# A change to a kernel

A Trainium2 kernel in raw Bass. Each change is traced through the code before it is run; then its result is given, and at the end why.

## The inputs

From the reference program:

~~~python
D_MODEL = 1024
BATCH = 1
SEQ = 2048
DEPTH = 1
DEC_BATCH = 8
DEC_SEQ = 1
PAST_LEN = 2048
PAGE_SIZE = 128
HEAD_DIM_A = 64
N_HEADS_A = D_MODEL // 128
N_KV_A = N_HEADS_A // 4
GROUP_A = N_HEADS_A // N_KV_A
WIDTH_A = N_HEADS_A * HEAD_DIM_A
WINDOW = 128
BLOCK_Q = 128
ROT_DIM = HEAD_DIM_A // 4
ROPE_THETA = 500000.0
HEAD_DIM_B = 128
N_HEADS_B = D_MODEL // 256
WIDTH_B = N_HEADS_B * HEAD_DIM_B
CHUNK_B = 64
EPS = 1e-6
PROJ_SIZES = [WIDTH_A, N_KV_A * HEAD_DIM_A, N_KV_A * HEAD_DIM_A, WIDTH_A,
              WIDTH_B, WIDTH_B, WIDTH_B, WIDTH_B]
D_IN = sum(PROJ_SIZES)
SPLIT_POINTS = [int(s) for s in np.cumsum(PROJ_SIZES)[:-1]]
kernel_name = 'hybrid_swa_sink_hgrn2_gated_merge_adaln_step'
_drawn_inputs = setup_inputs
def setup_inputs(seed: int = 0) -> dict:
    key = jax.random.key(seed)
    ks = jax.random.split(key, 24)
    f32 = jnp.float32
    nrm = lambda k, shape, s: jax.random.normal(k, shape, f32) * s
    D = D_MODEL
    return {
        'x_prompt': nrm(ks[0], (BATCH, SEQ, D), 1.0),
        'x_sample': nrm(ks[1], (DEC_BATCH, DEC_SEQ, D), 1.0),
        'cache_win_k': nrm(ks[2], (DEPTH, DEC_BATCH, WINDOW, N_KV_A, HEAD_DIM_A), 1.0),
        'cache_win_v': nrm(ks[3], (DEPTH, DEC_BATCH, WINDOW, N_KV_A, HEAD_DIM_A), 1.0),
        'state_hgrn': nrm(ks[4], (DEPTH, DEC_BATCH, N_HEADS_B, HEAD_DIM_B, HEAD_DIM_B), 0.3),
        'c_prompt': nrm(ks[5], (BATCH, D), 1.0),
        'c_sample': nrm(ks[6], (DEC_BATCH, D), 1.0),
        'w_ada': nrm(ks[7], (DEPTH, D, 3 * D), 0.5 * D ** -0.5),
        'b_ada': nrm(ks[8], (DEPTH, 3 * D), 0.02),
        'norm_g': 1.0 + nrm(ks[9], (DEPTH, D), 0.05),
        'w_in': nrm(ks[10], (DEPTH, D, D_IN), D ** -0.5),
        'q_norm_g': 1.0 + nrm(ks[11], (DEPTH, HEAD_DIM_A), 0.05),
        'k_norm_g': 1.0 + nrm(ks[12], (DEPTH, HEAD_DIM_A), 0.05),
        'sinks': nrm(ks[13], (DEPTH, N_HEADS_A), 0.5),
        'lb_logits': nrm(ks[14], (DEPTH + 1, WIDTH_B), 0.5),
        'o_norm_g': 1.0 + nrm(ks[15], (DEPTH, HEAD_DIM_B), 0.05),
        'w_merge': nrm(ks[16], (DEPTH, D, 2 * D), D ** -0.5),
        'b_merge': nrm(ks[17], (DEPTH, 2 * D), 0.1),
        'w_proj_a': nrm(ks[18], (DEPTH, WIDTH_A, D), WIDTH_A ** -0.5),
        'w_proj_b': nrm(ks[19], (DEPTH, WIDTH_B, D), WIDTH_B ** -0.5),
        'w_out': nrm(ks[20], (DEPTH, D, D), D ** -0.5),
    }
def setup_inputs(seed=0):
    import zlib
    import numpy as np
    out = dict(_drawn_inputs(seed))
    spreads = {}
    factors = {'q_norm_g': 27.185, 'sinks': 200.0, 'o_norm_g': 5.297, 'b_merge': 6.126}
    for name, (base, spread) in spreads.items():
        noise = np.random.default_rng([zlib.crc32(name.encode()), seed]).standard_normal(out[name].shape)
        drawn = base * np.exp(spread * noise) if base else spread * noise
        out[name] = __import__('jax').numpy.asarray(drawn.astype(out[name].dtype))
    for name, factor in factors.items():
        out[name] = (out[name] * factor).astype(out[name].dtype)
    return out
~~~

## The kernel

This version passes the check below. Parts that the changes do not touch are left out, as marked.

~~~python
import numpy as np
import concourse.bass as bass
from concourse import mybir
from contextlib import ExitStack
F32, F32R, I32, U8 = mybir.dt.float32, mybir.dt.float32r, mybir.dt.int32, mybir.dt.uint8
ALU, ACT, AX = mybir.AluOpType, mybir.ActivationFunctionType, mybir.AxisListType
D, SEQ, NS = 1024, 2048, 8
TB, NIT = 512, 4
P, KT, NT = 128, D // 128, TB // 128
HB = 4
DH, G, M4 = 64, 2, 4
EPS = 1e-6
NEG = -1e30
C_QA, C_KA, C_VA, C_ZA, C_QB, C_FB, C_IB, C_ZB = 0, 512, 640, 768, 1280, 1792, 2304, 2816
V_ADA, V_NG, V_BM, V_LB0, V_LB1, V_OG, NV = 0, 24, 32, 48, 52, 56, 57
def _merges():
    out = [(c, j) for j in range(4) for c in ("ga", "gb")]
    for j in range(8):
        out += [("pa", j), ("pb", j)] + ([("ga", j + 2), ("gb", j + 2)] if 1 < j < 6 else [])
    return out
UNITS = ([("B", t) for t in range(NT)] + [("A", t) for t in range(NT)] + [("za", m) for m in range(4)]
         + [("f", h) for h in range(4)] + [("qb", h) for h in range(4)] + [("ib", t) for t in range(NT)] + [("zb", h) for h in range(4)]
         + _merges()
         + [(o, t) for o in ("o0", "o1", "o2") for t in range(NT)])
NU = len(UNITS)
UIX = {u: n for n, u in enumerate(UNITS)}
OUT_COLS = {"o0": (0, 3), "o1": (3, 3), "o2": (6, 2)}
BLOCKS = ([("q", 3), ("k", 0), ("v", 0)] + [("q", m) for m in range(3)] + [("za", m) for m in range(4)]
          + [("f", h) for h in range(4)] + [("qb", h) for h in range(4)] + [("ib", h) for h in range(4)]
          + [("zb", h) for h in range(4)] + [u for u in _merges() if u[0] != "pb"]
          + [("out", j) for j in range(8)])
NB = len(BLOCKS)
BIX = {u: n for n, u in enumerate(BLOCKS)}
NSLOT, NRAW = 6, 3
SLOT = [n % NSLOT for n in range(22)] + [4, 5, 0, 1]
SLOT[18:22] = [0, 1, 2, 3]
SLOT += [(3 + n) % NSLOT for n in range(24)] + [3, 4, 5, 0, 1, 2, 3, 4]
def unit_blocks(u):
    kind, j = UNITS[u]
    if kind == "A":
        return [BIX[("q", m)] for m in range(3)]
    if kind == "B":
        return [BIX[("q", 3)], BIX[("k", 0)], BIX[("v", 0)]]
    if kind == "ib":
        return [BIX[("ib", h)] for h in range(4)]
    if kind in OUT_COLS:
        c, n = OUT_COLS[kind]
        return [BIX[("out", c + i)] for i in range(n)]
    return [BIX[("pa" if kind == "pb" else kind, j)]]
FIRST_UNIT, FINAL_UNIT = {}, {}
for _u in range(NU):
    for _b in unit_blocks(_u):
        FIRST_UNIT.setdefault(_b, _u)
        FINAL_UNIT[_b] = _u
GROUPS = {0: [["q3", "k0", "v0"], ["q0", "q1", "q2"], ["za0", "za1", "za2", "za3"], ["f0", "f1", "f2", "f3"],
              ["qb0", "qb1", "qb2", "qb3"], ["ib0", "ib1", "ib2", "ib3"], ["zb0", "zb1", "zb2", "zb3"],
              ["ga0", "gb0", "ga1", "gb1"], ["ga2", "gb2", "ga3", "gb3"], ["ga4", "gb4", "ga5", "gb5"],
              ["ga6", "gb6", "ga7", "gb7"]],
          1: [["pa0", "pa1"], ["pa2", "pa3"], ["pa4", "pa5"], ["pa6", "pa7"],
              ["out0", "out1", "out2", "out3"], ["out4", "out5", "out6", "out7"]]}
GROUPS = {it: [[BIX[(n[:-1], int(n[-1]))] for n in g] for g in gs] for it, gs in GROUPS.items()}
EARLY = {BIX[n]: v for n, v in {("q", 3): .5, ("k", 0): .5, ("v", 0): 1, ("q", 0): 2, ("q", 1): 2.5,
                                ("q", 2): 3}.items()}
OUT_AT = (56.5, 57.5, 58, 59.5, 60.5, 61.5, 64.5, 65.5)
SPOT, HOLDER, ATTACH, BURST_AT = [], [], {}, {}
COST = {"A": 3, "B": 3, "pa": 2, "pb": 2, "o0": 3, "o1": 3, "o2": 2}
BEGIN = [0]
for _u in range(NIT * NU):
    BEGIN.append(BEGIN[-1] + COST.get(UNITS[_u % NU][0], 4))
IDEAL, _due = [0] * (NIT * NB), []
for _n in reversed(range(NIT * NB)):
    _t = BEGIN[NU * (_n // NB) + FIRST_UNIT[_n % NB]] - 7
    _due.append(min([_t] + [_t_ - 2.75 for _t_ in _due[-1:]]))
    IDEAL[_n] = max([_u for _u in range(NIT * NU) if BEGIN[_u + 1] <= _due[-1]] + [0])
_holder, _prev = {}, -1
for _n in range(NIT * NB):
    _it, _b = divmod(_n, NB)
    kind, j = BLOCKS[_b]
    _spot = max([SPOT[-1] if SPOT else -1, _n - NRAW if _n < 8 else -1, _holder.get(SLOT[_b], -1),
                 int(IDEAL[_n]) if _n >= 8 else -1])
    if _n - NRAW in BURST_AT and _n >= 8:
        _spot = max(_spot, int(BURST_AT[_n - NRAW] + .5))
    assert _spot < _it * NU + FIRST_UNIT[_b], (_n, _spot)
    SPOT.append(_spot)
    HOLDER.append(_holder.get(SLOT[_b], -1))
    ATTACH.setdefault(_spot, []).append(_n)
    _holder[SLOT[_b]] = _it * NU + FINAL_UNIT[_b]
    if (_n, _b) in [(_n, b) for g in GROUPS.get(_it, []) for b in g]:
        _prev = max(_prev + .5, _spot + 1, NU + 29.5 if _it else 0)
        if _n in EARLY:
            _prev = EARLY[_n]
        if kind == "out":
            _prev = NU + OUT_AT[j]
        BURST_AT[_n] = _prev
        assert kind in ("q", "k", "v", "out") or _prev < _it * NU + FIRST_UNIT[_b] + (1 if _n in EARLY else 0), (_n, _prev)
SIDE, USES, BANK, PARTS = {}, {b: [] for b in ("XA", "XB", "XC", "XD")}, {}, {}
def put(it, u, hf, task, a, bank=None, key=None):
    SIDE.setdefault((it, u, hf), []).append((task, a, bank, key or (it, task, a)))
for _t in range(NT):
    BANK[(-1, "xT", _t)] = "XB" if _t % 2 else "XA"
    USES[BANK[(-1, "xT", _t)]].append((-1, "xT", _t))
SAMPLE_SLOT = {}
S_AT = (18, 20, 23, 26, 28, 31, 33, 36, 38)
def at_half(it, n, *rest):
    put(it, n // 2, n % 2, *rest)
put(0, 0, 0, "xturn", 3)
for it in range(NIT):
# ... lines 108 to 120 left out
    for _t in range(NT):
# ... lines 122 to 126 left out
    for _n in range(9):
        if _n >= 1:
            at_half(it, S_AT[_n], "PT", _n - 1, "XB")
        if _n < 8:
            at_half(it, S_AT[_n], "S", _n, "XA")
        if _n >= 1:
            at_half(it, S_AT[_n] + 1, "PV", _n - 1, "XB")
        if _n < 8:
            at_half(it, S_AT[_n] + 1, "norm", _n)
    put(it, 20, 0, "dg", 0, "XA")
    for _l in range(7):
        at_half(it, 42 + 2 * _l, "level", _l, "XA" if _l % 2 else "XB")
    for _t in range(NT):
        put(it, 28 + _t, 0, "KT", _t, "XC")
        put(it, 28 + _t, 1, "o", _t, "XB")
        put(it, 28 + _t, 1, "st", _t, "XA")
    put(it, 32, 0, "onorm", 0)
    for _t in range(NT):
        at_half(it, 67 + _t, "yT", _t, "XB" if _t % 2 else "XA")
    if it < NIT - 1:
        for _n, _t in enumerate((2, 3, 0, 1)):
            put(it, (40, 41, 46, 47)[_n], 1, "xst", _t)
        put(it, 50, 1, "rstd", 0)
        for _t in range(NT):
            put(it, (55, 56, 63, 65)[_t], 1, "sx_", _t)
            put(it, (60, 61, 64, 66)[_t], 1, "xT", _t, "XB" if _t % 2 else "XA")
            put(it, (61, 63, 65, 67)[_t], 0, "hh", _t)
    if it == 0:
        for _n in range(11):
            _s = SAMPLE_SLOT[(0, _n)] + 1
            put(0, int(_s), int(2 * _s) % 2, "sy" if _n in (0, 1, 5) else "sx", _n, "XC")
        put(0, 33, 0, "sQ", 0, "XC")
        for _r in range(2):
            _u = (43, 52)[_r]
            put(0, _u, 0, "sT", _r, "XC"), put(0, _u + 1, 1, "sS", _r, "XC"), put(0, _u + 3, 0, "snorm", _r)
            put(0, _u + 4, 1, "sP", _r, "XC"), put(0, _u + 6, 0, "sO", _r, "XC")
    if it == 1:
        for _b in range(NS):
            at_half(1, _b + 1, "vB", _b, "XD")
            at_half(1, _b + 2, "so", _b, "XC", (1, "so", 0))
        put(1, 6, 0, "soss", 0, "XC")
        for _n in range(6):
            _s = SAMPLE_SLOT[(1, _n)] + 1
            put(1, int(_s), int(2 * _s) % 2, "sx", _n, "XC")
            if _n >= 4:
                _s += 1 + (_n == 4)
                put(1, int(_s), int(2 * _s) % 2, "sOT", _n - 4, "XC")
for it in range(NIT):
    for u in range(NU):
        for hf in (0, 1):
            for _task, _a, _bank, _key in SIDE.get((it, u, hf), []):
                if _bank:
                    if _key not in BANK:
                        BANK[_key] = _bank
                        USES[_bank].append(_key)
                    PARTS.setdefault(_key, []).append((_task, _a))
USE = {key: n for b in USES for n, key in enumerate(USES[b])}
TH = {(c, j): j for c in ("za", "f", "zb") for j in range(4)}
TH.update({(c, j): (4, 6, 0, 2, 0, 2, 0, 2)[j] + (c == "gb") for j in range(8) for c in ("ga", "gb")})
TH_PREV, _last = {}, {}
for _it in range(NIT):
    for _u in UNITS:
        if _u in TH:
# ... lines 190 to 192 left out
SEMS = (["D0_full", "D1_full", "D0_free", "D1_free"] + [f"X{c}_{w}" for c in "ABCD" for w in ("full", "free")]
# ... lines 194 to 201 left out
class Eng:
    def __init__(self, eng, own, sems):
        self.e, self.own, self.sems = eng, own, sems
        self.n, self.seen, self.at = {}, {}, None
    def wait_ge(self, name, n):
        if n > self.seen.get(name, 0):
            self.e.wait_ge(self.sems[name], n)
            self.seen[name] = n
    def done(self, ins, name=None, at=None, by=1):
        name = name or self.own
        self.n[name] = self.n.get(name, 0) + by
        ins.then_inc(self.sems[name], by)
        self.at = (name, at or self.n[name])
    def settle(self):
        self.wait_ge(*self.at)
    def unit_full(self, it, u):
        self.wait_ge(f"D{u % 2}_full", (it * NU + u) // 2 + 1)
    def unit_left(self, it, kind, j):
        u = UIX[(kind, j)]
        self.wait_ge(f"D{u % 2}_free", (it * NU + u) // 2 + 1)
    def leave(self, ins, it, u):
        self.done(ins, f"D{u % 2}_free", (it * NU + u) // 2 + 1)
    def full(self, *key):
        self.wait_ge(f"{BANK[key]}_full", USE[key] + 1)
    def freed(self, *key):
        self.wait_ge(f"{BANK[key]}_free", USE[key] + 1)
    def free(self, ins, *key):
        self.done(ins, f"{BANK[key]}_free", USE[key] + 1)
def build(nc, A, O):
    ctx = ExitStack()
    with ctx:
        def sb(name, shape, dt=F32):
            return ctx.enter_context(nc.sbuf_tensor(name, shape, dt))
# ... lines 235 to 250 left out
        state = sb("state", [P, HB, P])
        kT = sb("kT", [P, P + TB])
        vtok = sb("vtok", [P, NT + 1, P])
        kbuf = sb("kbuf", [P, NT, 2 * DH])
        h_hi, h_lo = sb("h_hi_t", [P, KT, TB], F32R), sb("h_lo_t", [P, KT, TB], F32R)
        w_raw = sb("w_raw", [P, NRAW, KT, P])
        w_hi, w_lo = sb("w_hi_t", [P, NSLOT, KT, P], F32R), sb("w_lo_t", [P, NSLOT, KT, P], F32R)
        R1 = sb("x_or_AT", [P, 2048])
        x_t = R1[:, :].rearrange("p (s n) -> p s n", s=2)
        AT = R1[:, :].rearrange("p (h n) -> p h n", h=HB)
        grow = R1[:, 0:D]
        first = ExitStack()
        R2 = first.enter_context(nc.sbuf_tensor("p_or_hf", [P, 1024], F32))
        first.close()
        esel_t = sb("esel_t", [P, 1024], F32R)
        p_t = R2[:, :].rearrange("p (m n) -> p m n", m=M4)
        R3 = sb("PT_or_qa", [P, 1024])
        PT = R3[:, :].rearrange("p (a n) -> p a n", a=2)
        hf = [r[:, :].rearrange("p (k n) -> p k n", k=KT) for r in (R2, R3)]
        th = sb("th_t", [P, 4, TB])
        yf = sb("yf_t", [P, 2, TB])
        sqt = th[:, 2:4]
        qa, q3 = (yf[:, :, c:c + w].rearrange("p s (n d) -> p s n d", d=DH) for c, w in ((0, 384), (384, 128)))
        acc = sb("acc_t", [P, TB])
        kst = sb("kst_t", [P, HB, P])
        hS, yS = sb("hS_or_yS", [P, KT, 32]), sb("cT_or_ab", [P, KT, 32])
        srow = sb("srow", [P, TB])
        first = ExitStack()
        rowsS = first.enter_context(nc.sbuf_tensor("rowsS", [8, 1280], F32))
        first.close()
        rowsR = sb("rows_r", [8, 1280], F32R)
        qkS, vS, ibS = rowsS[:, 0:640], rowsS[:, 640:768], rowsS[:, 768:1280]
# ... lines 283 to 285 left out
        AT32 = kst[:, :, :].rearrange("p h (t i) -> p (h t) i", t=NT)
        sq_in = ibS[:, 0:256]
        esel = esel_t[0:8, :].rearrange("p (b n) -> p b n", b=NS)
        ib_hi, ib_lo = rowsR[:, 0:512], rowsR[:, 768:1280]
        qz_b = R3[:, :].rearrange("p (h b c) -> p h b c", h=HB, b=NS)
        vrow, selbc = kst[0:NV, 0], kst[:, 1]
        first = ExitStack()
        s_st = first.enter_context(nc.sbuf_tensor("s_st", [P, NS, HB * P], F32))
        first.close()
        ya_hi, ya_lo = sb("ya_hi_t", [P, 4, TB], F32R), sb("ya_lo_t", [P, 4, TB], F32R)
        first = ExitStack()
        sza = first.enter_context(nc.sbuf_tensor("silu_za", [P, 4, TB], F32))
        ibtok = first.enter_context(nc.sbuf_tensor("ibtok", [P, NT, HB * P], F32))
        first.close()
        first = ExitStack()
        xr = first.enter_context(nc.sbuf_tensor("xr", [P, NT, D], F32))
        first.close()
        yb_hi, yb_lo = sb("yb_hi_t", [P, 4, TB], F32R), sb("yb_lo_t", [P, 4, TB], F32R)
        first = ExitStack()
        qq = first.enter_context(nc.sbuf_tensor("qq", [P, HB, TB], F32))
        ff = first.enter_context(nc.sbuf_tensor("ff", [P, HB, TB], F32))
        kk = first.enter_context(nc.sbuf_tensor("kk", [P, HB, TB], F32))
        qT = first.enter_context(nc.sbuf_tensor("qT_or_szb", [P, M4, TB], F32))
        first.close()
        szb = qT
        y_hi, y_lo = sb("y_hi_t", [P, KT, TB], F32R), sb("y_lo_t", [P, KT, TB], F32R)
        def thx(kind, j):
            n = TH[(kind, j)]
            return th[:, n, :] if n < 4 else (R2, R3)[n // 2 - 2][:, TB * (n % 2):TB * (n % 2) + TB]
        def f32(ap):
            return ap.bitcast(F32)
        sm = sb("sm", [P, 688])
        def small(n, start=[0]):
            a = sm[:, start[0]:start[0] + n]
            start[0] += n
            return a
# ... lines 322 to 330 left out
        def part(n, start=[0]):
            a = sS[:, start[0]:start[0] + n]
            start[0] += n
            return a
# ... lines 335 to 341 left out
        pb = {}
        for b, w in (("D0", 512), ("D1", 512), ("XA", 1024), ("XB", 1024), ("XC", 512), ("XD", 512)):
            pb[b] = ctx.enter_context(nc.psum_tensor(f"ps_{b}", [P, w], F32))
        XA, XB, XC, XD = (pb[b] for b in ("XA", "XB", "XC", "XD"))
        S = {n: ctx.enter_context(nc.semaphore("s_" + n)) for n in SEMS}
        def flat(t, n):
            return t.rearrange("p h n -> p (h n)")[:, 0:n]
        ada = [flat(t, 2 * D) for t in (qq[:, :, :], ff[:, :, :], kk[:, :, :], qT[:, :, :], sza[:, :, :],
                                        ibtok[:, :, :], s_st[:, 0:4], th[:, :, :])]
        gate_w = [ada[k].rearrange("p (k n) -> p k n", k=2) for k in (1, 2, 4, 5)]
        x_p = [x_t[:, 0], x_t[:, 1]] + [s_st[:, 4 + 2 * n:6 + 2 * n].rearrange("p a n -> p (a n)") for n in (0, 1)]
        mod_rows = ada[0]
        cT = yS
        xs_row = R3[0:8, :]
        bg = R1[:, D:2 * D]
        lm_in = acc[:, 0:80]
        w_in, w_merge = A["w_in"][0], A["w_merge"][0]
        w_pa, w_pb, w_out = A["w_proj_a"][0], A["w_proj_b"][0], A["w_out"][0]
        x, xs = A["x_prompt"][0], A["x_sample"][:, 0, :]
        def block_dmas(n):
            kind, j = BLOCKS[n % NB]
            dst = w_raw[:, n % NRAW]
            if kind in ("q", "za"):
                c = (C_QA if kind == "q" else C_ZA) + DH * j
                return [(dst[:, :, DH * g:DH * g + DH],
                         w_in[:, c + 256 * g:c + 256 * g + DH].rearrange("(k p) c -> p k c", p=P))
                        for g in range(G)]
            if kind == "pa":
                cs = slice(P * j, P * j + P)
                return [(dst[DH * g:DH * g + DH, 0:4, :],
# ... lines 372 to 383 left out
        for it in (0, 1):
# ... lines 385 to 390 left out
        def _(sp):
            s = Eng(sp, "none", S)
            def load(dst, src, name, **kw):
                s.done(sp.dma_start(dst, src, **kw), name, by=16)
# ... lines 395 to 398 left out
            def ada_load(k):
                load(ada[k], A["w_ada"][0, P * k:P * k + P, 0:2 * D], f"ada{k}")
# ... lines 401 to 413 left out
            def weights(n):
                if n >= NRAW:
                    s.wait_ge("w_lo", n - NRAW + 1)
                    if n - NRAW in bursts:
                        s.wait_ge(*bursts[n - NRAW])
                for dst, src in block_dmas(n):
                    load(dst, src, f"w_in{n % NRAW}")
            def x_tile(it, t):
                load(x_t[:, t % 2], x[(it + 1) * TB + P * t:(it + 1) * TB + P * t + P, :], f"x_in{t % 2}")
            later = {}
            for it in range(NIT):
                b0 = it * NU
                if it < NIT - 1:
                    later.setdefault(b0 + 33, []).append(("xst", it, 0))
                    later.setdefault(b0 + 43, []).append(("x01", it, 0))
                    later.setdefault(b0 + 60, []).append(("x23", it, 2))
                    later.setdefault(b0 + 61, []).append(("x23", it, 3))
                later.setdefault(b0 + 59, []).append(("xr", it, 0))
                for t in range(NT):
                    if it == NIT - 1:
                        later.setdefault(b0 + 64 + t, []).append(("out1", it, t))
                    later.setdefault(b0 + 68 + t, []).append(("out", it, t))
            later.setdefault(3, []).append(("win", 0, 0))
            later.setdefault(40, []).append(("ckv", 0, 0))
            later.setdefault(50, []).append(("ckv", 0, 1))
            later.setdefault(60, []).append(("sst", 0, 0))
            for b in range(NS):
                later.setdefault(NU + b + 1, []).append(("sso", 1, b))
            later.setdefault(NU + 57, []).append(("xsr", 1, 0))
            later.setdefault(2 * NU + 2, []).append(("ys", 1, 0))
            events = [(u, e) for u in sorted(later) for e in later[u]]
            def event(what, it, a):
                if what == "xst":
                    s.full(it, "o", 3)
# ... lines 448 to 451 left out
                elif what == "x23":
                    s.full(it, "xT", a - 2)
                    x_tile(it, a)
                elif what == "xr":
                    s.unit_full(it, 59)
                    for t in range(NT):
                        r0 = it * TB + P * t
                        load(xr[:, t, :], x[r0:r0 + P, :], f"xr{t}")
                elif what == "out":
                    s.wait_ge("s_o", 4 * it + a + 1)
                    r0 = it * TB + P * a
                    c0 = 768 if it == NIT - 1 else 0
                    load(O[0][0, r0:r0 + P, c0:D], xr[:, a, c0:D], f"out{a}")
                elif what == "out1":
                    s.wait_ge("s_o1", a + 1)
                    r0 = it * TB + P * a
                    load(O[0][0, r0:r0 + P, 0:768], xr[:, a, 0:768], f"out{a}")
                elif what == "win":
                    for n, src in ((5, A["cache_win_k"]), (6, A["cache_win_v"])):
                        load(O[n][0, :, 0:P - 1], src[0, :, 1:P], "fin")
                elif what == "ckv":
                    s.full(0, "PV", 7)
                    s.wait_ge("s_rows", 1)
# ... lines 475 to 481 left out
                        load(ckv[:, n], A[c][0, 4 * a:4 * a + 4].rearrange("b p g d -> p b (g d)"), "ckv")
                    s.wait_ge("s_win", 32)
                    s.wait_ge("ckv", 64 * a + 32)
                    for n in range(2):
                        load(ckv[0:1, n], O[5 + n][0, 4 * a:4 * a + 4, P - 1:P].rearrange("b p g d -> p b (g d)"), "ckv")
                elif what == "sst":
                    s.unit_full(0, 59)
                    for b in range(NS):
                        load(s_st[:, b].rearrange("p (h v) -> p h v", h=HB),
                             A["state_hgrn"][0, b].rearrange("h k v -> k h v"), f"s_st{b}")
                elif what == "sso":
                    s.freed(1, "vB", a)
                    load(O[7][0, a].rearrange("h k v -> k h v"), s_st[:, a].rearrange("p (h v) -> p h v", h=HB),
                         "s_st_out")
                elif what == "xsr":
                    s.wait_ge("s_yb", 1)
                    s.wait_ge("s_win", 32)
                    load(rowsS[:, 0:D], xs, "xsr")
                elif what == "ys":
# ... lines 501 to 523 left out
            for _, e in events:
                event(*e)
            s.wait_ge("k_sc", NIT)
            s.freed(NIT - 1, "st", 3)
            for n, src in ((2, kbuf[:, 3, :]), (3, vtok[:, NT, :])):
                load(O[n][0, 0].rearrange("p g d -> p (g d)"), src, "fin")
            load(O[4][0, 0].rearrange("h k v -> k h v"), state[:, :, :], "fin")
            for t in range(NT):
                s.wait_ge(f"out{t}", 16 * NIT + 16)
            s.wait_ge("s_win", 32)
            s.wait_ge("s_st_out", 16 * NS)
            s.wait_ge("fin", 16 * 6)
        @blk.tensor
        def _(pe):
# ... lines 538 to 556 left out
            def x_turn(it, t, src):
                key = (it, "xT", t)
                bank = pb[BANK[key]]
                s.wait_ge(f"{BANK[key]}_free", USE[key])
                s.wait_ge("xn", 4 * (it + 1) + t + 1)
                for k in range(KT):
                    ins = tr(bank[:, P * k:P * k + P], src[:, P * k:P * k + P], ident[:, :])
                s.done(ins, f"{BANK[key]}_full")
# ... lines 565 to 573 left out
            def dense(it, u, hf_):
# ... lines 575 to 578 left out
                if hf_ == 0:
                    s.wait_ge(f"D{u % 2}_free", (it * NU + u) // 2)
                    s.wait_ge("w_lo", it * NB + blocks[-1] + 1)
                    if u < NT:
                        s.wait_ge("h_lo", 4 * it + u + 1)
# ... lines 584 to 610 left out
            def side(it, task, a, key):
# ... lines 612 to 681 left out
                elif task == "sS":
                    s.freed(0, "sQ", 0)
                    s.freed(0, "sT", a)
                    for b_ in range(4):
                        ins = mm(bank[0:8, P * b_:P * b_ + P], qz[:, 4 * a + b_], kTs[:, b_, :], start=True, stop=True)
                elif task == "sP":
                    s.wait_ge("s_p", a + 1)
                    for b_ in range(4):
                        ins = tr(bank[:, 8 * b_:8 * b_ + 8], ps_s[:, b_, :], ident[0:8, 0:8])
                elif task == "sO":
                    s.freed(0, "sP", a)
                    for b_ in range(4):
                        for g in range(G):
                            ins = mm(bank[DH * g:DH * g + DH, M4 * b_:M4 * b_ + M4], ckv[:, 1, b_, DH * g:DH * g + DH],
                                     pTs[:, 8 * b_ + M4 * g:8 * b_ + M4 * g + M4], start=True, stop=True)
                elif task == "vB":
                    s.wait_ge("s_ib", 1)
                    mm(bank[:, :], esel[:, a, :], ib_hi, start=True, stop=False)
                    ins = mm(bank[:, :], esel[:, a, :], ib_lo, start=False, stop=True)
                elif task == "so":
                    s.freed(1, "vB", a)
                    s.wait_ge("esel", 1)
                    for h in range(HB):
                        ins = mm(bank[32 * h:32 * h + 32, 0:P], qz_b[:, h, a, :], s_st[:, a, P * h:P * h + P],
                                 start=a == 0, stop=a == NS - 1)
                elif task == "soss":
                    s.wait_ge("s_sq", 1)
                    ins = tr(bank[:, 0:P], srow[:, 0:P], ident[:, :])
                elif task == "sOT":
                    s.freed(1, "sx", 4 + a)
                    for c in range(4):
                        ins = tr(bank[0:NS, P * c:P * c + P], oT[:, 4 * a + c, :], ident[:, :])
                elif task == "dg":
                    s.wait_ge("kk", 4 * it + 4)
                    s.unit_left(it, "qb", 3)
                    for n in range(16):
                        h, c = n // NT, P * (n % NT)
                        for g in range(4):
                            r = slice(c + 32 * g, c + 32 * g + 32)
                            ins = mm(bank[32 * g:32 * g + 32, 32 * n:32 * n + 32], kk[:, h, r], qq[:, h, r],
                                     start=True, stop=True)
                elif task == "level":
# ... lines 724 to 801 left out
        def _(act):
            fn = nc.scalar.activation
            s = Eng(act, "act_step", S)
            def split_hi(n):
                s.wait_ge(f"w_in{n % NRAW}", came[n])
                if HOLDER[n] >= 0:
                    s.unit_full(*divmod(HOLDER[n], NU))
                s.done(fn(w_hi[:, SLOT[n % NB]], w_raw[:, n % NRAW], ACT.Copy), "w_hi")
            def squares(src, t, junk):
                for c in range(2):
                    s.wait_ge("xst", s.n.get("xst", 0))
                    s.done(fn(junk, src[:, 512 * c:512 * c + 512], ACT.Square,
                              accum_out=xst[:, 2 * t + c:2 * t + c + 1]), "xst")
            def scale_x(it, t, src):
                s.wait_ge("rstd", it + 2)
                s.done(fn(src, src, ACT.Copy, scale=rst[:, t:t + 1]), "xn")
            def h_high(it, t):
                if it >= 0 and t == 0:
                    s.unit_full(it, UIX[("gb", 7)])
                s.freed(it, "xT", t)
                s.done(fn(h_hi[:, :, P * t:P * t + P], hf[t % 2], ACT.Copy), "h_hi")
# ... lines 823 to 884 left out
            def high(dst, n):
                s.done(fn(dst, yf[:, n % 2, :] if dst.shape[-1] == TB else
                          yf[:, n % 2, :].rearrange("p (m n) -> p m n", m=4), ACT.Copy), "yh", n + 1)
# ... lines 888 to 998 left out
        def _(dve):
            v = nc.vector
            tt, ts, stt, cp = v.tensor_tensor, v.tensor_scalar, v.scalar_tensor_tensor, v.tensor_copy
            s = Eng(dve, "dve_step", S)
            def do(ins, name=None):
                s.done(ins, name)
                s.settle()
            def leave(ins, it, u):
                s.leave(ins, it, u)
                s.settle()
            def free(ins, *key):
                s.free(ins, *key)
                s.settle()
            def bear():
                v.memset(idle[:, :], 0.0)
            def rsqrt(out, a, t, u):
                do(ts(t.bitcast(I32), a.bitcast(I32), 1, None, ALU.logical_shift_right))
                do(ts(out.bitcast(I32), t.bitcast(I32), -1.0, float(0x5F3759DF), ALU.mult, ALU.add))
                for _ in range(3):
                    do(tt(t, out, out, ALU.mult))
                    do(tt(u, t, a, ALU.mult))
                    do(ts(t, u, -0.5, 1.5, ALU.mult, ALU.add))
                    do(tt(out, out, t, ALU.mult))
            def rotate(q, row, n):
                x16 = q[:, :, 0:16].rearrange("p n (c d) -> p n c d", c=2)
                np_ = q.shape[0]
                r1, r2 = rt1[0:np_, 0:n], rt2[0:np_, 0:n]
                row = row[0:np_]
                s.done(tt(r1, x16, row[:, 0:8].unsqueeze(1).unsqueeze(1).broadcast_to([np_, n, 2, 8]), ALU.mult))
                for c in range(2):
                    s.done(tt(r2[:, :, c, :], x16[:, :, 1 - c, :],
                              row[:, 8 + 8 * c:16 + 8 * c].unsqueeze(1).broadcast_to([np_, n, 8]), ALU.mult))
                s.settle()
                return tt(x16, r1, r2, ALU.add)
            def wide(c0, n):
                return vec[:, c0:c0 + KT].unsqueeze(2).broadcast_to([P, KT, n])
            def row_scales(it):
                s.wait_ge("xst", 8 * (it + 2))
                do(tt(xw3, xst[:, 0:8:2], xst[:, 1:8:2], ALU.add))
                do(ts(xw3, xw3, 1.0 / D, EPS, ALU.mult, ALU.add))
                rsqrt(rst, xw3, xw1, xw2)
                do(ts(rst, rst, 1.0, None, ALU.mult), "rstd")
            def modulate(it, t):
                s.full(it, "xT", t)
                s.wait_ge("h_lo", 4 * (it + 1) + t - 1)
                bank = pb[BANK[(it, "xT", t)]]
                for k in range(KT):
                    ins = ts(hf[t % 2][:, k, :], bank[:, P * k:P * k + P], gscale[:, k, 8:9], shift[:, k, 8:9],
                             ALU.mult, ALU.add)
                free(ins, it, "xT", t)
# ... lines 1049 to 1102 left out
            def evac(it, u):
# ... lines 1104 to 1146 left out
                elif kind == "pa":
                    s.unit_left(it, "ga", j)
                    s.unit_full(it, u)
                    leave(stt(acc[:, :], thx("ga", j), 1.0, bank[:, :], ALU.add, ALU.mult), it, u)
                elif kind == "pb":
                    n = 16 * it + 8 + j
                    s.unit_left(it, "gb", j)
                    s.unit_full(it, u)
                    s.wait_ge("yl", n - 1)
                    y, a, b = yf[:, n % 2, :], slice(0, P), slice(P, TB)
                    if j == 7:
                        do(stt(y[:, a], thx("gb", j)[:, a], 1.0, bank[:, a], ALU.add, ALU.mult))
                        s.done(tt(y[:, a], y[:, a], acc[:, a], ALU.add), "y7f")
                        leave(stt(y[:, b], thx("gb", j)[:, b], 1.0, bank[:, b], ALU.add, ALU.mult), it, u)
                        do(tt(y[:, b], y[:, b], acc[:, b], ALU.add), "yf")
                    else:
                        leave(stt(y, thx("gb", j), 1.0, bank[:, :], ALU.add, ALU.mult), it, u)
                        do(tt(y, y, acc[:, :], ALU.add), "yf")
                elif kind in OUT_COLS:
                    c0, w = P * OUT_COLS[kind][0], P * OUT_COLS[kind][1]
                    s.unit_full(it, u)
                    leave(tt(acc[:, 0:w], bank[:, 0:w], gate_bc[:, c0:c0 + w], ALU.mult), it, u)
                    s.wait_ge(f"xr{j}", 16 * (it + 1))
                    do(tt(xr[:, j, c0:c0 + w], xr[:, j, c0:c0 + w], acc[:, 0:w], ALU.add), {"o2": "s_o", "o1": "s_o1" if it == NIT - 1 else None}.get(kind))
            def blocks(a, w):
                r = a[:, :, 0:TB].rearrange("p h (n c r) -> p h n c r", c=2, r=w)
                return r[:, :, :, 0, :], r[:, :, :, 1, :]
            def yf_slot(n):
                s.wait_ge("yl", n - 1)
                return yf[:, n % 2, :].rearrange("p (m n) -> p m n", m=4)
            def side(it, task, a, key):
                if key in USE:
                    bank = pb[BANK[key]]
                if task == "late":
                    s.done(ts(selbc, ones[:, :], sel[:, 8:9], None, ALU.mult))
                    s.wait_ge("p_bg", 16)
                    do(ts(bg, bg, 0.5, None, ALU.mult), "p_late")
                elif task == "gb":
                    s.full(*key)
                    free(stt(gate_bc[:, :], XB[:, :], 0.5, bg, ALU.mult, ALU.add), *key)
                elif task == "gS":
                    s.full(*key)
                    free(tt(gate_s[:, :, :], bank[:, 0:64].rearrange("p (k b) -> p k b", k=KT), wide(V_ADA + 2 * KT, NS),
                            ALU.add), *key)
                    do(ts(gate_s[:, :, :], gate_s[:, :, :], 0.5, None, ALU.mult))
                elif task == "dg":
                    s.full(*key)
# ... lines 1194 to 1363 left out
                    free(stt(yS[:, 0:4, 4 * a:4 * a + 4], bank[:, 0:16].rearrange("p (b m) -> p m b", b=4), 0.5,
                             zaS[:, :, 4 * a:4 * a + 4], ALU.mult, ALU.mult), *key)
                elif task == "vB":
                    s.full(*key)
                    s.wait_ge("s_f", a + 1)
                    for h in range(HB):
                        o = s_st[:, a, P * h:P * h + P]
                        ins = stt(o, bank[:, P * h:P * h + P], kS[:, h, a:a + 1], o, ALU.mult, ALU.add)
                    free(ins, *key)
                elif task == "so" and a == NS - 1:
                    s.full(*key)
                    free(cp(srow[:, 0:P], bank[:, 0:P]), *key)
                    do(tt(srow[:, P:2 * P], srow[:, 0:P], srow[:, 0:P], ALU.mult))
                    do(v.tensor_reduce(u8, srow[:, P:2 * P], AX.X, ALU.add))
                    do(ts(u8, u8, 1.0 / P, EPS, ALU.mult, ALU.add))
                    rsqrt(rs8, u8, t8, mv[:, 0:1])
                    do(ts(srow[:, 0:P], srow[:, 0:P], rs8, None, ALU.mult), "s_sq")
                elif task == "soss":
                    s.full(*key)
                    free(stt(yS[:, 4:8, 0:NS], bank[:, 0:P].rearrange("p (h b) -> p h b", b=32)[:, :, 0:NS],
# ... lines 1384 to 1421 left out
        def _(pool):
            g_ = nc.gpsimd
            s = Eng(pool, "pool_step", S)
            def split_lo(n):
                s.wait_ge("w_hi", n + 1)
                c = SLOT[n % NB]
                for k in range(0, KT, 2):
                    ins = g_.tensor_tensor(w_lo[:, c, k:k + 2], w_raw[:, n % NRAW, k:k + 2], f32(w_hi[:, c, k:k + 2]),
                                           ALU.subtract)
                s.done(ins, "w_lo")
            def h_low(it, t):
                s.wait_ge("h_hi", 4 * (it + 1) + t + 1)
                c = slice(P * t, P * t + P)
                for k in range(0, KT, 2):
                    ins = g_.tensor_tensor(h_lo[:, k:k + 2, c], hf[t % 2][:, k:k + 2], f32(h_hi[:, k:k + 2, c]), ALU.subtract)
                s.done(ins, "h_lo")
            def low(dst, hi, n):
                s.wait_ge("yh", n + 1)
                src = yf[:, n % 2, :]
                if dst.shape[-1] != TB:
                    src = src.rearrange("p (m n) -> p m n", m=4)
                s.done(g_.tensor_tensor(dst, src, f32(hi), ALU.subtract), "yl", n + 1)
# ... lines 1444 to 1447 left out
            for it in range(NIT):
                for u in range(NU):
                    for hf_ in (0, 1):
# ... lines 1451 to 1459 left out
                        for task, a, _, key in SIDE.get((it, u, hf_), []):
                            if task == "at0":
                                if it:
                                    s.full(it - 1, "xT", 3)
                                    s.freed(it - 1, "xT", 3)
                                else:
                                    s.freed(0, "gb", 0)
# ... lines 1467 to 1469 left out
                                s.done(ins, "at0")
                            elif task == "hh":
                                h_low(it, a)
                            elif task == "PV" and a % 2:
                                c = slice(P * (a // 2), P * (a // 2) + P)
                                low(ya_lo[:, :, c], ya_hi[:, :, c], 16 * it + a // 2)
                            elif task == "yT":
                                c = slice(P * a, P * a + P)
                                low(yb_lo[:, :, c], yb_hi[:, :, c], 16 * it + 4 + a)
                            elif task == "vB":
                                s.wait_ge(f"s_st{a}", 16)
                                o = s_st[:, a].rearrange("p (h n) -> p h n", h=HB)
                                s.done(g_.tensor_tensor(o, o, fS[:, :, a:a + 1].broadcast_to([P, HB, P]), ALU.mult), "s_f")
                        if hf_ and UNITS[u][0] == "pb" and UNITS[u][1] < 7:
                            j = UNITS[u][1]
                            low(y_lo[:, j, :], y_hi[:, j, :], 16 * it + 8 + j)
def constants():
    p = np.arange(P)
# ... lines 1488 to 1495 left out
    pos = np.concatenate([np.arange(SEQ).reshape(SEQ // P, P), np.full((1, P), SEQ)]).astype(np.float32)
    ang = (pos[:, :, None] * inv[None, None, :]).astype(np.float32)
    table = np.concatenate([np.cos(ang), -np.sin(ang), np.sin(ang)], -1)
    c["c_rope"] = table.transpose(1, 0, 2).reshape(P, -1)
    key = np.arange(2 * P)
    rel = p[:, None] + P - key[None, :]
    c["c_amask"] = np.where((rel >= 0) & (rel < P), 0.0, NEG)
    lm = np.zeros((P, 5, 16))
# ... lines 1504 to 1511 left out
OUTS = [(1, SEQ, D), (NS, 1, D), (1, 1, P, G, DH), (1, 1, P, G, DH), (1, 1, HB, P, P),
        (1, NS, P, G, DH), (1, NS, P, G, DH), (1, NS, HB, P, P)]
INS = ["x_prompt", "x_sample", "cache_win_k", "cache_win_v", "state_hgrn", "c_prompt", "c_sample", "w_ada",
       "b_ada", "norm_g", "w_in", "q_norm_g", "k_norm_g", "sinks", "lb_logits", "o_norm_g", "w_merge",
       "b_merge", "w_proj_a", "w_proj_b", "w_out"]
def kernel(**inputs):
    import concourse.bacc as bacc
    from concourse.bass_utils import run_bass_kernel_spmd
    nc = bacc.Bacc("TRN2", target_bir_lowering=False, num_devices=1, dynamic_dma_scratch_size=1024)
    arrays = {n: np.ascontiguousarray(inputs[n]) for n in INS}
    arrays.update(constants())
    aps = {n: nc.dram_tensor(f"in_{n}", a.shape, mybir.dt.from_np(a.dtype), kind="ExternalInput").ap()
           for n, a in arrays.items()}
    outs = [nc.dram_tensor(f"out_{n}_dram", s, F32, kind="ExternalOutput").ap() for n, s in enumerate(OUTS)]
    build(nc, aps, outs)
    r = run_bass_kernel_spmd(nc, [{f"in_{n}": a for n, a in arrays.items()}], core_ids=[0])
    return tuple(r.results[0][f"out_{n}_dram"] for n in range(len(OUTS)))
~~~

## The check

Each version is built for the chip and then run in the instruction-level simulator with its race detector on. The run must end, and the outputs must be finite and agree with the reference within bounds. A version can fail by a data race, a semaphore race, a deadlock, NaN or inf, wrong values, a read of memory that it has not written, or a refusal by the build. The simulator fills memory that was never written with NaN and refuses most reads of bytes that still belong to an earlier tile.

## Change 1, to the kernel above

~~~diff
--- before.py
+++ after.py
@@ -21,10 +21,10 @@
 UNITS = ([("B", t) for t in range(NT)] + [("A", t) for t in range(NT)] + [("za", m) for m in range(4)]
          + [("f", h) for h in range(4)] + [("qb", h) for h in range(4)] + [("ib", t) for t in range(NT)] + [("zb", h) for h in range(4)]
          + _merges()
-         + [(o, t) for o in ("o0", "o1", "o2") for t in range(NT)])
+         + [(o, t) for o in ("o0", "o1") for t in range(NT)])
 NU = len(UNITS)
 UIX = {u: n for n, u in enumerate(UNITS)}
-OUT_COLS = {"o0": (0, 3), "o1": (3, 3), "o2": (6, 2)}
+OUT_COLS = {"o0": (0, 4), "o1": (4, 4)}
 BLOCKS = ([("q", 3), ("k", 0), ("v", 0)] + [("q", m) for m in range(3)] + [("za", m) for m in range(4)]
           + [("f", h) for h in range(4)] + [("qb", h) for h in range(4)] + [("ib", h) for h in range(4)]
           + [("zb", h) for h in range(4)] + [u for u in _merges() if u[0] != "pb"]
@@ -32,9 +32,9 @@
 NB = len(BLOCKS)
 BIX = {u: n for n, u in enumerate(BLOCKS)}
 NSLOT, NRAW = 6, 3
-SLOT = [n % NSLOT for n in range(22)] + [4, 5, 0, 1]
+SLOT = [n % NSLOT for n in range(22)] + [4, 5, 2, 3]
 SLOT[18:22] = [0, 1, 2, 3]
-SLOT += [(3 + n) % NSLOT for n in range(24)] + [3, 4, 5, 0, 1, 2, 3, 4]
+SLOT += [n % NSLOT for n in range(24)] + list(range(8))
 def unit_blocks(u):
     kind, j = UNITS[u]
     if kind == "A":
@@ -61,9 +61,9 @@
 GROUPS = {it: [[BIX[(n[:-1], int(n[-1]))] for n in g] for g in gs] for it, gs in GROUPS.items()}
 EARLY = {BIX[n]: v for n, v in {("q", 3): .5, ("k", 0): .5, ("v", 0): 1, ("q", 0): 2, ("q", 1): 2.5,
                                 ("q", 2): 3}.items()}
-OUT_AT = (56.5, 57.5, 58, 59.5, 60.5, 61.5, 64.5, 65.5)
+OUT_AT = (56.5, 57.5, 58, 59.5, 60.5, 61, 61.5, 62.5)
 SPOT, HOLDER, ATTACH, BURST_AT = [], [], {}, {}
-COST = {"A": 3, "B": 3, "pa": 2, "pb": 2, "o0": 3, "o1": 3, "o2": 2}
+COST = {"A": 3, "B": 3, "pa": 2, "pb": 2}
 BEGIN = [0]
 for _u in range(NIT * NU):
     BEGIN.append(BEGIN[-1] + COST.get(UNITS[_u % NU][0], 4))
@@ -76,6 +76,8 @@
 for _n in range(NIT * NB):
     _it, _b = divmod(_n, NB)
     kind, j = BLOCKS[_b]
+    if SLOT[_b] >= NSLOT:
+        _holder[SLOT[_b]] = _it * NU + UIX[("pa", 7)]
     _spot = max([SPOT[-1] if SPOT else -1, _n - NRAW if _n < 8 else -1, _holder.get(SLOT[_b], -1),
                  int(IDEAL[_n]) if _n >= 8 else -1])
     if _n - NRAW in BURST_AT and _n >= 8:
@@ -148,9 +150,9 @@
             put(it, (40, 41, 46, 47)[_n], 1, "xst", _t)
         put(it, 50, 1, "rstd", 0)
         for _t in range(NT):
-            put(it, (55, 56, 63, 65)[_t], 1, "sx_", _t)
-            put(it, (60, 61, 64, 66)[_t], 1, "xT", _t, "XB" if _t % 2 else "XA")
-            put(it, (61, 63, 65, 67)[_t], 0, "hh", _t)
+            put(it, (55, 56, 62, 63)[_t], 1, "sx_", _t)
+            put(it, (60, 61, 63, 64)[_t], 1, "xT", _t, "XB" if _t % 2 else "XA")
+            put(it, (61, 62, 64, 65)[_t], 0, "hh", _t)
     if it == 0:
         for _n in range(11):
             _s = SAMPLE_SLOT[(0, _n)] + 1
@@ -162,9 +164,9 @@
             put(0, _u + 4, 1, "sP", _r, "XC"), put(0, _u + 6, 0, "sO", _r, "XC")
     if it == 1:
         for _b in range(NS):
-            at_half(1, _b + 1, "vB", _b, "XD")
-            at_half(1, _b + 2, "so", _b, "XC", (1, "so", 0))
-        put(1, 6, 0, "soss", 0, "XC")
+            put(1, _b + 1, 0, "vB", _b, "XD")
+            put(1, _b + 2, 0, "so", _b, "XC", (1, "so", 0))
+        put(1, 10, 0, "soss", 0, "XC")
         for _n in range(6):
             _s = SAMPLE_SLOT[(1, _n)] + 1
             put(1, int(_s), int(2 * _s) % 2, "sx", _n, "XC")
@@ -254,7 +256,17 @@
         kbuf = sb("kbuf", [P, NT, 2 * DH])
         h_hi, h_lo = sb("h_hi_t", [P, KT, TB], F32R), sb("h_lo_t", [P, KT, TB], F32R)
         w_raw = sb("w_raw", [P, NRAW, KT, P])
-        w_hi, w_lo = sb("w_hi_t", [P, NSLOT, KT, P], F32R), sb("w_lo_t", [P, NSLOT, KT, P], F32R)
+        s_st, wide_w = [], []
+        for n in ("hi", "lo"):
+            first = ExitStack()
+            first.enter_context(nc.sbuf_tensor(f"six_{n}", [P, NSLOT * KT * P], F32))
+            half = first.enter_context(nc.sbuf_tensor(f"s_st_{n}", [P, NS // 2, HB * P], F32))
+            s_st += [half[:, b] for b in range(NS // 2)]
+            wide_w.append(half)
+            first.close()
+            wide_w.append(sb(f"w_{n}_t", [P, NSLOT + 2, KT, P], F32R))
+        st_a, w_hi, st_b, w_lo = wide_w
+        ya_hi, ya_lo = (w[:, NSLOT:].rearrange("p s k c -> p (s k c)").rearrange("p (m n) -> p m n", m=4) for w in (w_hi, w_lo))
         R1 = sb("x_or_AT", [P, 2048])
         x_t = R1[:, :].rearrange("p (s n) -> p s n", s=2)
         AT = R1[:, :].rearrange("p (h n) -> p h n", h=HB)
@@ -289,10 +301,6 @@
         ib_hi, ib_lo = rowsR[:, 0:512], rowsR[:, 768:1280]
         qz_b = R3[:, :].rearrange("p (h b c) -> p h b c", h=HB, b=NS)
         vrow, selbc = kst[0:NV, 0], kst[:, 1]
-        first = ExitStack()
-        s_st = first.enter_context(nc.sbuf_tensor("s_st", [P, NS, HB * P], F32))
-        first.close()
-        ya_hi, ya_lo = sb("ya_hi_t", [P, 4, TB], F32R), sb("ya_lo_t", [P, 4, TB], F32R)
         first = ExitStack()
         sza = first.enter_context(nc.sbuf_tensor("silu_za", [P, 4, TB], F32))
         ibtok = first.enter_context(nc.sbuf_tensor("ibtok", [P, NT, HB * P], F32))
@@ -347,9 +355,9 @@
         def flat(t, n):
             return t.rearrange("p h n -> p (h n)")[:, 0:n]
         ada = [flat(t, 2 * D) for t in (qq[:, :, :], ff[:, :, :], kk[:, :, :], qT[:, :, :], sza[:, :, :],
-                                        ibtok[:, :, :], s_st[:, 0:4], th[:, :, :])]
+                                        ibtok[:, :, :], st_a[:, :, :], th[:, :, :])]
         gate_w = [ada[k].rearrange("p (k n) -> p k n", k=2) for k in (1, 2, 4, 5)]
-        x_p = [x_t[:, 0], x_t[:, 1]] + [s_st[:, 4 + 2 * n:6 + 2 * n].rearrange("p a n -> p (a n)") for n in (0, 1)]
+        x_p = [x_t[:, 0], x_t[:, 1]] + [st_b[:, 2 * n:2 * n + 2].rearrange("p a n -> p (a n)") for n in (0, 1)]
         mod_rows = ada[0]
         cT = yS
         xs_row = R3[0:8, :]
@@ -431,14 +439,14 @@
                 later.setdefault(b0 + 59, []).append(("xr", it, 0))
                 for t in range(NT):
                     if it == NIT - 1:
-                        later.setdefault(b0 + 64 + t, []).append(("out1", it, t))
-                    later.setdefault(b0 + 68 + t, []).append(("out", it, t))
+                        later.setdefault(b0 + 60 + t, []).append(("out1", it, t))
+                    later.setdefault(b0 + 64 + t, []).append(("out", it, t))
             later.setdefault(3, []).append(("win", 0, 0))
             later.setdefault(40, []).append(("ckv", 0, 0))
             later.setdefault(50, []).append(("ckv", 0, 1))
-            later.setdefault(60, []).append(("sst", 0, 0))
+            later.setdefault(NU, []).append(("sst", 0, 0))
             for b in range(NS):
-                later.setdefault(NU + b + 1, []).append(("sso", 1, b))
+                later.setdefault(NU + b + 2, []).append(("sso", 1, b))
             later.setdefault(NU + 57, []).append(("xsr", 1, 0))
             later.setdefault(2 * NU + 2, []).append(("ys", 1, 0))
             events = [(u, e) for u in sorted(later) for e in later[u]]
@@ -460,12 +468,12 @@
                 elif what == "out":
                     s.wait_ge("s_o", 4 * it + a + 1)
                     r0 = it * TB + P * a
-                    c0 = 768 if it == NIT - 1 else 0
+                    c0 = 512 if it == NIT - 1 else 0
                     load(O[0][0, r0:r0 + P, c0:D], xr[:, a, c0:D], f"out{a}")
                 elif what == "out1":
                     s.wait_ge("s_o1", a + 1)
                     r0 = it * TB + P * a
-                    load(O[0][0, r0:r0 + P, 0:768], xr[:, a, 0:768], f"out{a}")
+                    load(O[0][0, r0:r0 + P, 0:512], xr[:, a, 0:512], f"out{a}")
                 elif what == "win":
                     for n, src in ((5, A["cache_win_k"]), (6, A["cache_win_v"])):
                         load(O[n][0, :, 0:P - 1], src[0, :, 1:P], "fin")
@@ -485,13 +493,13 @@
                     for n in range(2):
                         load(ckv[0:1, n], O[5 + n][0, 4 * a:4 * a + 4, P - 1:P].rearrange("b p g d -> p b (g d)"), "ckv")
                 elif what == "sst":
-                    s.unit_full(0, 59)
+                    s.unit_full(0, NU - 1)
                     for b in range(NS):
-                        load(s_st[:, b].rearrange("p (h v) -> p h v", h=HB),
+                        load(s_st[b].rearrange("p (h v) -> p h v", h=HB),
                              A["state_hgrn"][0, b].rearrange("h k v -> k h v"), f"s_st{b}")
                 elif what == "sso":
                     s.freed(1, "vB", a)
-                    load(O[7][0, a].rearrange("h k v -> k h v"), s_st[:, a].rearrange("p (h v) -> p h v", h=HB),
+                    load(O[7][0, a].rearrange("h k v -> k h v"), s_st[a].rearrange("p (h v) -> p h v", h=HB),
                          "s_st_out")
                 elif what == "xsr":
                     s.wait_ge("s_yb", 1)
@@ -702,7 +710,7 @@
                     s.freed(1, "vB", a)
                     s.wait_ge("esel", 1)
                     for h in range(HB):
-                        ins = mm(bank[32 * h:32 * h + 32, 0:P], qz_b[:, h, a, :], s_st[:, a, P * h:P * h + P],
+                        ins = mm(bank[32 * h:32 * h + 32, 0:P], qz_b[:, h, a, :], s_st[a][:, P * h:P * h + P],
                                  start=a == 0, stop=a == NS - 1)
                 elif task == "soss":
                     s.wait_ge("s_sq", 1)
@@ -1167,7 +1175,7 @@
                     s.unit_full(it, u)
                     leave(tt(acc[:, 0:w], bank[:, 0:w], gate_bc[:, c0:c0 + w], ALU.mult), it, u)
                     s.wait_ge(f"xr{j}", 16 * (it + 1))
-                    do(tt(xr[:, j, c0:c0 + w], xr[:, j, c0:c0 + w], acc[:, 0:w], ALU.add), {"o2": "s_o", "o1": "s_o1" if it == NIT - 1 else None}.get(kind))
+                    do(tt(xr[:, j, c0:c0 + w], xr[:, j, c0:c0 + w], acc[:, 0:w], ALU.add), "s_o" if kind == "o1" else "s_o1" if it == NIT - 1 else None)
             def blocks(a, w):
                 r = a[:, :, 0:TB].rearrange("p h (n c r) -> p h n c r", c=2, r=w)
                 return r[:, :, :, 0, :], r[:, :, :, 1, :]
@@ -1367,7 +1375,7 @@
                     s.full(*key)
                     s.wait_ge("s_f", a + 1)
                     for h in range(HB):
-                        o = s_st[:, a, P * h:P * h + P]
+                        o = s_st[a][:, P * h:P * h + P]
                         ins = stt(o, bank[:, P * h:P * h + P], kS[:, h, a:a + 1], o, ALU.mult, ALU.add)
                     free(ins, *key)
                 elif task == "so" and a == NS - 1:
@@ -1478,7 +1486,7 @@
                                 low(yb_lo[:, :, c], yb_hi[:, :, c], 16 * it + 4 + a)
                             elif task == "vB":
                                 s.wait_ge(f"s_st{a}", 16)
-                                o = s_st[:, a].rearrange("p (h n) -> p h n", h=HB)
+                                o = s_st[a].rearrange("p (h n) -> p h n", h=HB)
                                 s.done(g_.tensor_tensor(o, o, fS[:, :, a:a + 1].broadcast_to([P, HB, P]), ALU.mult), "s_f")
                         if hf_ and UNITS[u][0] == "pb" and UNITS[u][1] < 7:
                             j = UNITS[u][1]
~~~

### Trace

**Step 1. Hunks in order.**
- `UNITS`, `OUT_COLS`: twelve output units become eight, 512 columns each. NU changes.
- `SLOT`: zb2 and zb3 go to slots 2 and 3, merges start at 0, out blocks take 0 to 7.
- `OUT_AT`, `COST`: burst times of out5 to out7 and the o-unit cost change.
- `_holder` for slots 6 and 7 is forced to pa7.
- `sx_`, `xT`, `hh` for later tiles move earlier.
- `vB`, `so`, `soss` in iteration 1 spread from half units to whole units, on XD and XC.
- SBUF: `w_hi`, `w_lo` become eight slots. Slots 6 and 7 are also `ya_hi`, `ya_lo` and the two halves of `s_st`, now a list.
- `ada[6]` and `x_p` use `st_a`, `st_b`.
- SP events `out1`, `out`, `sst`, `sso` move, and the output column split is 512.
- The semaphore name of the final add changes.
- `so`, `vB`, `sst`, `sso` index the list.

**Step 2. Unit count and D banks.** 28 units precede the merges, which add 8 + 16 + 8 = 32, so o0 is 60 to 63, o1 is 64 to 67 and NU = 68. `unit_full` uses `u % 2` and `(it * NU + u) // 2 + 1`. NU is even, so parity carries across iterations: unit 67 of iteration 0 gives D1 count 34, and unit 1 of iteration 1 gives 69 // 2 + 1 = 35.

**Step 3. Widths.** `w = P * 4` = 512 fp32, which is one 2 KiB bank. The Trainium skill allows 512 output columns per matmul. `acc` is [P, 512] and `pb["D0"]` is 512 wide. o0 covers columns 0 to 511 and o1 covers 512 to 1023, so nothing is skipped or repeated. If the left-out part of `dense` takes consecutive slots, out0-3 have 0-3 and out4-7 have 4-7. ib has 0-3, B has 0-2 and A has 3-5, all consecutive.

**Step 4. Space and aliases.** `six_hi` is 6 × 8 × 128 = 6144 floats and `half` is 4 × 512 = 2048. After `first.close()`, `w_hi_t` takes 8 × 1024 = 8192, their exact sum. Slots 6 and 7 hold 2048 floats, matching `ya_hi` at 4 × 512. The unpack order `st_a, w_hi, st_b, w_lo` matches the append order. The total does not grow, since the old `ya` pair had the same size. The pairing of `s_st` with `ya` existed before; the out6/out7 weights are the new tenant.

**Step 5. Can out6 or out7 overwrite `ya` while pa reads it?** `_holder[SLOT[_b]] = _it * NU + UIX[("pa", 7)]` gives 58. `split_hi` waits `unit_full(*divmod(HOLDER[n], NU))` before writing. pa7 is the last A-projection unit, and matmuls complete in program order, so earlier pa units are finished too. `split_lo` waits `w_hi`, which closes the low half.

**Step 6. Can the next `ya` overwrite out6 or out7 under o1?** The first `ya` block of the next iteration follows PV 0 at half 21 and PV 1 at half 24 (units 10 and 12). PE issues those after unit 67. The printed chain is `low` after `yh`; the wait ahead of the `yf` data on ACT and DVE is partly left out, but its data come from PV. Any writer fed by PV is therefore behind o1. Pool's `low` waits `yh`.

**Step 7. `sst` against the weights.** The loads now wait `s.unit_full(0, NU - 1)`, D1 at 34, after o1's last matmul. That matmul waited on `w_lo` of out7, so both split writers are behind it as well. The old point, 59, would have been too early; the move is necessary and complete. Pool's first use waits `s_st{a}` at 16.

**Step 8. Weight placement.** Merge index i uses slot i % 6. gb6 is index 18 (slot 0, final unit 51), pa5 is slot 1 (53), ga7 is slot 2 (54), gb7 is slot 3 (55), pa6 is slot 4 (57), pa7 is slot 5 (pb7, 59). With BEGIN[60] as zero, due times for out0 to out7 are -15.25, -12.5, -9.75, -7, 0.75, 3.5, 6.25, 9. The spots without bursts are 53, 53, 54, 55, 59, 59, 60, 61. All lie below first units 60 and 64. Each is at or above its holder.

In iteration 1, bursts raise out3 to 57, and out6, out7 remain 60, 61. The assertion holds.

At the wrap, q3, k, v, q0 follow holder 63, while q1, q2 follow 67; their first units are in the next iteration. zb2 and zb3 follow ib's 23 against units 26 and 27. ga1 and gb1 follow 26 and 27 against 30 and 31.

**Step 9. Do the earlier bursts deadlock?** The out6 burst at 61.5 needs a load that waits `w_lo` of out3 (spot 57) and out3's burst (59.5). out7 at 62.5 needs out4's split (59) and burst (60.5). out5 at 61 needs out2's split and burst 58. Every dependency points backward. The group's `sx` puts follow `SAMPLE_SLOT`, whose setting is left out. If it is the last burst, sx 4 is at 60.5, sOT 0 at 62.5, sx 5 at 63.5, sOT 1 at 64.5, in order on XC.

**Step 10. Next-tile preparation.** xT at 60, 61, 63, 64 (half 1) and hh at 61, 62, 64, 65 (half 0). `modulate` for t = 2 waits `h_lo` at 4(it+1)+1, made at 61; t = 3 waits for +2, made at 62. Thus `hf[0]` and `hf[1]` are not overwritten early. x23 loads follow xT 0 and xT 1 at 60 and 61, before `sx_` at 62 and 63. `h_high` waits for gb7 (55), the last reader of the old h.

**Step 11. `vB` and `so`.** b = 0: vB at unit 1, so at 2. b = 3: 4 and 5. b = 7: 8 and 9. `so` waits `s.freed(1, "vB", a)`, and DVE's vB waits `s_f` at a + 1. `sso` b is at NU + b + 2, one unit behind its vB, and waits for its freeing. soss at unit 10 follows so 7 and waits `s_sq`.

Is XC held too long? The key `(1, "so", 0)` now lasts from 2 to 9. Another XC use inside that span would make PE wait on a free that needs a later `so`. Printed iteration 1 users are KT at 28 and sample work whose bursts start no earlier than NU + 29.5. Lines 108 to 126 are left out, so this remains open rather than proved.

**Step 12. Shared scratch under the longer span.** `esel` lies in R2, which is `p_t`. vB 7 reads it at unit 8, before S 0 at 9 on PE, and probabilities need S. `qz_b` lies in R3, which is `PT`. so 7 reads it at unit 9, before PT 0 at unit 10, so the PT evacuation is behind it. The margin is one unit but ordered by PE. `ya` at unit 12 must also be behind the `sso` stores; that ACT wait is in left-out lines.

**Step 13. Output events.** `"s_o" if kind == "o1"` gives four increments per iteration, matching `4 * it + a + 1`. `s_o1` comes from o0 in the last iteration only. Stores split at 512 match the two units, and the final wait of 16 × NIT + 16 stays right.

**Step 14. Operands.** `s_st[a][:, ...]` is F32 in SBUF, as before, for PE, DVE, Pool and DMA. Dimensions of `flat(st_a)` and `st_b[:, 2 * n:2 * n + 2]` give 2048 and 1024. No illegal operand appears.

**Step 15. Weighing.** No printed line yields a fault. The riskiest new access is the out6/out7 weights in the `ya`/`s_st` bytes, closed by the pa7 holder and by `s.unit_full(0, NU - 1)`. The open risk is an unseen XC user during units 2 to 9, which would be a deadlock. The forecast is a pass.

Verdict before the run: it passes the check (chance of passing: 80 in 100).

### Result

The version passed the check.

## Why change 1 passed

A near version failed with a data race:

~~~text
RaceCondition: Single-core race (core 0)
WRITE(p_or_hf) without proper synchronization with prior op READ(esel_t) which is PE instruction #3074, but this WRITE is only synchronized with PE instructions through #3068.
Prior Instruction I-4307 :  PE Matmult out=[dt.float32@ps_XD_set:[[512, 128], [1, 512]]] in=[dt.float32r@rows_r_set+768:[[1280, 8], [1, 512]], dt.float32r@esel_t_set+896:[[1024, 8], [1, 128]]] start_tensor_calc=False stop_tensor_calc=True tile_size=(32, 128) tile_position=(0, 0)  update:S[s_XD_full]++1
[cut]
~~~

From that version to this one:

~~~diff
--- before.py
+++ after.py
@@ -165,7 +165,7 @@
     if it == 1:
         for _b in range(NS):
-            put(1, _b + 2, 0, "vB", _b, "XD")
-            put(1, _b + 3, 0, "so", _b, "XC", (1, "so", 0))
-        put(1, 11, 0, "soss", 0, "XC")
+            put(1, _b + 1, 0, "vB", _b, "XD")
+            put(1, _b + 2, 0, "so", _b, "XC", (1, "so", 0))
+        put(1, 10, 0, "soss", 0, "XC")
         for _n in range(6):
             _s = SAMPLE_SLOT[(1, _n)] + 1
~~~

The place that the near version breaks is `esel_t`. It takes the bytes that `p_or_hf` (R2) gives back at `first.close()`, and `p_t` is a view of R2. The selector rows read by `vB` therefore share bytes with the attention probabilities of iteration 1.

`put(1, _b + 1, 0, "vB", _b, "XD")` places vB 7 at unit 8, half 0. `S_AT[0]` is 18, so S 0 stands at unit 9, half 0. PE thus issues vB 7 before S 0. The Trainium skill states that matmuls complete in program order, so a write of `p_t` that has waited for S 0 is also behind the read of `esel_t`.

The near version put vB 7 at unit 9, half 0. S 0 joins that list earlier in the source, then so 6, then vB 7. Its message names a PE read of `esel_t` at offset 896, which is 7 × 128, hence vB 7, and `update:S[s_XD_full]` agrees. The write to `p_or_hf` was ordered only through PE #3068. Four matmuls of so 6 and two of vB 7 bring the count to #3074, so #3068 is likely the last of S 0. The writer is not named; the probability step is likely.

The rule, two accesses to the same bytes with nothing ordering them, comes from the check and the message.

On a chip. No chip run of this version is shown, and a pass in the simulator leaves that open.

The trace in hindsight. Step 12 decided it: vB 7 at unit 8, S 0 at unit 9, the same pair that the near version puts in the other order. Step 15 ranked the out6 and out7 weights as riskiest, while the near failure lay in step 12's pair.

The pass settles, for this check, step 11's doubt about another XC user during units 2 to 9 and step 12's about `ya` against the `sso` stores. Step 9 assumed how `SAMPLE_SLOT` is set, step 6 relied on partly unseen waits before the `ya` data, and step 3 assumed consecutive slots in `dense`. In the near version so 7 stands at unit 10 behind PT 0, a likely second hazard on R3 (not in the printed message); the passing version has so 7 at unit 9.

To carry over. When side tasks are moved to later units, find what else lives in the bytes they read, and check that the last read is issued before the PE task whose completion releases the new writer. Within one half, count the order in which the tasks were put.
